# A change to a kernel

A Trainium2 kernel in raw Bass for eight cores. Each change is traced through the code before it is run; then its result is given, and at the end why.

## The inputs

From the reference program:

~~~python
D_MODEL = 2048
BATCH = 8
SEQ = 2048
DEPTH = 1
MIX_WIDTH = D_MODEL
POOL_WIDTH = D_MODEL // 2
POOL_WINDOWS = (2, 4, 8, 16)
POOL_GROUP = POOL_WIDTH // len(POOL_WINDOWS)
RET_WIDTH = MIX_WIDTH - POOL_WIDTH
RET_HEADS = 4
RET_HEAD_DIM = RET_WIDTH // RET_HEADS
RET_CHUNK = 128
ROPE_BASE = 10000.0
D_FF = -(-8 * D_MODEL // (3 * 256)) * 256
IN_WIDTH = POOL_WIDTH + 4 * RET_WIDTH
N_MOD = 6
EPS = 1e-6
kernel_name = 'hybrid_pool_retention_encoder_block'
def setup_inputs(seed: int = 0) -> dict:
    key = jax.random.key(seed)
    ks = jax.random.split(key, 20)
    f32 = jnp.float32
    L = DEPTH
    def nrm(k, shape, fan_in):
        return jax.random.normal(k, shape, f32) * (fan_in ** -0.5)
    base = np.log(-np.log(1.0 - 2.0 ** (-5.0 - np.arange(RET_HEADS)))).astype(np.float32)
    return {
        'x': jax.random.normal(ks[0], (BATCH, SEQ, D_MODEL), f32),
        'c': jax.random.normal(ks[1], (BATCH, D_MODEL), f32),
        'w_ada': nrm(ks[2], (L, D_MODEL, N_MOD * D_MODEL), D_MODEL),
        'b_ada': 0.02 * jax.random.normal(ks[3], (L, N_MOD * D_MODEL), f32),
        'norm1_g': 1.0 + 0.02 * jax.random.normal(ks[4], (L, D_MODEL), f32),
        'w_in': nrm(ks[5], (L, D_MODEL, IN_WIDTH), D_MODEL),
        'pool_w': nrm(ks[6], (L, len(POOL_WINDOWS), POOL_GROUP, POOL_GROUP), POOL_GROUP),
        'pool_scale': 1.0 + 0.02 * jax.random.normal(ks[7], (L, POOL_WIDTH), f32),
        'ret_decay_fwd': jnp.asarray(base)[None, :] + 0.05 * jax.random.normal(ks[8], (L, RET_HEADS), f32),
        'ret_decay_bwd': jnp.asarray(base)[None, :] + 0.05 * jax.random.normal(ks[9], (L, RET_HEADS), f32),
        'w_out': nrm(ks[10], (L, MIX_WIDTH, D_MODEL), MIX_WIDTH),
        'norm2_g': 1.0 + 0.02 * jax.random.normal(ks[11], (L, D_MODEL), f32),
        'w_gate': nrm(ks[12], (L, D_MODEL, D_FF), D_MODEL),
        'w_up': nrm(ks[13], (L, D_MODEL, D_FF), D_MODEL),
        'w_down': nrm(ks[14], (L, D_FF, D_MODEL), D_FF),
        'final_g': 1.0 + 0.02 * jax.random.normal(ks[15], (D_MODEL,), f32),
    }
~~~

## The kernel

This version passes the check below. Parts that the changes do not touch are left out, as marked.

~~~python
import numpy as np
import concourse.bass as bass
import concourse.mybir as mybir
from concourse.bass_utils import run_bass_kernel_spmd
F32 = mybir.dt.float32
BF16 = mybir.dt.bfloat16
U8 = mybir.dt.uint8
ALU = mybir.AluOpType
AF = mybir.ActivationFunctionType
AX = mybir.AxisListType
S = 2048
D = 2048
KC = 16
DFF = 5632
NFC = 44
NCH = 16
NH = 4
DH = 256
EPS = 1e-6
NCORES = 8
NDS = 6
NJP = NFC // 2
LN16 = -2.772588722239781
class Tally:
    def __init__(self, nc):
        self.nc = nc
        self.handle = {}
        self.count = {}
        self.value = {}
        self.final = False
    def sem(self, name):
        if name not in self.handle:
            self.handle[name] = self.nc.alloc_semaphore(name)
        return self.handle[name]
    def done(self, name, *event, by=1):
        h = self.sem(name)
        self.count[name] = self.count.get(name, 0) + by
        if event:
            if self.final:
                assert self.value[event] == (name, self.count[name]), event
            else:
                assert event not in self.value, event
                self.value[event] = (name, self.count[name])
        return h, by
    def landed(self, name, *event):
        return self.done(name, *event, by=16)
    def at(self, *event):
        if not self.final:
            return None, 1
        name, v = self.value[event]
        return self.handle[name], v
class Waits:
    def __init__(self, e):
        self.e = e
        self.top = {}
    def wait_ge(self, sem, v):
        if self.top.get(id(sem), 0) < v:
            self.top[id(sem)] = v
            self.e.wait_ge(sem, v)
class Count:
    def wait_ge(self, *a, **k):
        return self
    then_inc = matmul = transpose = activation = tensor_copy = tensor_tensor = tensor_scalar = wait_ge
    scalar_tensor_tensor = reciprocal = reduce_sum = memset = dma_start = wait_ge
class Arena:
    def __init__(self, nc, nbytes):
        self.t = nc.alloc_sbuf_tensor("arena", [128, nbytes], U8)
        self.n = nbytes
        self.off = 0
    def take(self, n):
        o = self.off
        self.off += (n + 63) // 64 * 64
        assert self.off <= self.n, f"SBUF arena overflow {self.off}>{self.n}"
        return o
    def at(self, off, shape, dtype, parts=128):
        esz = 2 if dtype == BF16 else 4
        ne = int(np.prod(shape))
        assert off + ne * esz <= self.n
        ap = self.t[0:parts, off:off + ne * esz].bitcast(dtype)
        if len(shape) == 2:
            ap = ap.rearrange("p (a b) -> p a b", b=shape[1])
        elif len(shape) == 3:
            ap = ap.rearrange("p (a b c) -> p a b c", b=shape[1], c=shape[2])
        return ap
    def alloc(self, shape, dtype, parts=128):
        esz = 2 if dtype == BF16 else 4
        return self.at(self.take(int(np.prod(shape)) * esz), shape, dtype, parts)
def v256(ap):
    return ap.rearrange("p (a b) -> p a b", b=256)
def v512(ap):
    return ap.rearrange("p (a b) -> p a b", b=512)
WIN_ORDER = [("p", 3), ("p", 2), ("p", 1), ("p", 0)] + [(c, h) for h in range(NH) for c in ("k", "v", "q", "g")]
WIN_BASE = {"p": 0, "q": 1024, "k": 2048, "v": 3072, "g": 4096}
WIN_SLOT = ["W0", "W1", "A0", "W1", "A0", "W0", "W1", "A0", "W0", "W1", "A0", "W0", "W1", "A0", "W0", "W1", "A0", "W0", "W1", "A0"]
SHIFT_SLOT = ["W2", "A1", "KVa", "KVb", "W2", "A1", "KVa", "W2"]
LANES = [(v, col) for v in (3, 4, 2) for col in range(KC)]
WO_ORDER = (0, 1, 3, 2, 4, 5, 6, 7)
GU_SEQ = [(0, 0), (0, 2), (0, 3), (1, 0), (1, 2), (1, 3), (0, 1), (1, 1)] + [(jp, tt) for jp in range(2, NJP) for tt in range(4)]
class Plan:
# ... lines 100 to 128 left out
    def add(self, *step):
        self.steps.append(step)
    def bank(self, b, *emptied_by):
        prior, self.freed[b] = self.freed[b], emptied_by
        return prior
    def stat(self, *used_by):
        s_ = self.nstat % 16
        self.nstat += 1
        prior, self.stat_used[s_] = self.stat_used.get(s_), used_by
        return s_, prior
    def grp(self, key, tile):
        g = self.ngrp
        self.ngrp += 1
        self.slab_end[key] = ("grp", g)
        self.tile_end[tile] = ("grp", g)
        return g, g % 3, self.bank(g % 3, "ev", g)
    def mod_slab(self, v, cb, bank):
        self.add("mod", v, cb, bank, self.bank(bank, "modT", v) if cb == 0 else None)
    def ada_load(self):
        if self.nada < 8:
            self.add("adaload", self.nada)
            self.nada += 1
    def lane_load(self):
        if self.nlane < len(LANES):
            self.add("laneload", self.nlane)
            self.nlane += 1
    def mod_jobs(self):
        for cb in range(8):
            self.mod_slab(0, cb, 3)
            if cb != 3:
                self.ada_load()
            yield
        for i in range(len(LANES)):
            self.add("laneA", i)
            yield
            self.add("laneB", i)
            self.lane_load()
            yield
    def mod_step(self):
        if self.nmod < 8 + 2 * len(LANES):
            next(self.jobs)
            self.nmod += 1
    def xload(self, m):
        self.add("xload", m)
    def norm(self, m):
        self.add("nrm", m, *self.stat("xn", m))
    def xtr(self, m):
        if m < NCH:
            self.add("xtr", m, self.bank(4, "hT", m, 0), self.bank(5, "hT", m, 1))
    def norm_ahead(self, m):
        if m < NCH:
            self.norm(m)
            if m + 4 < NCH:
                self.xload(m + 4)
    def prefetch(self, upto):
        while self.nwin < min(upto, len(WIN_ORDER)):
            self.add("winload", self.nwin)
            self.nwin += 1
    def pool_group(self, gi, fc, tt):
        g, b, fr = self.grp(("p", gi), tt)
        self.grp_of["p", gi, fc, tt] = g
        self.add("pgrp", gi, fc, tt, g, b, fr)
    def pool_win(self, gi, fc):
        for part in range(max(1, gi) if gi != 1 else 2):
            self.add("pwin", gi, fc, part)
            yield
    def pool_lin(self, gi):
        for tt in range(4):
            k = self.nstg
            self.nstg += 1
            bk = [4 + (2 * (k + 1) + dc) % 4 for dc in range(2)]
            self.add("plin", gi, tt, k, bk, [self.bank(bk[dc], "plev", gi, tt, dc) for dc in range(2)])
            yield
    def tables(self):
        self.add("tab0")
        for h in range(NH):
            for item in range(5):
                self.add("tab", h, item)
                yield
# ... lines 208 to 230 left out
        after = {0: (4,), 1: (5,), 2: (6, 7)}
# ... lines 232 to 258 left out
        def stream_a():
            yield from self.pool_win(3, 1)
            yield from self.pool_lin(3)
            self.add("pwload", 1)
            yield from self.pool_win(2, 0)
            yield from self.pool_win(2, 1)
            yield from self.pool_lin(2)
            self.add("pwload", 0)
        sa_ = stream_a()
        order = [(1, fc, tt) for fc in range(2) for tt in range(4)] + [(0, fc, tt) for tt in range(4) for fc in range(2)]
        for i, (gi, fc, tt) in enumerate(order):
# ... lines 270 to 291 left out
        for tt in range(4):
# ... lines 293 to 296 left out
    def cs_load(self):
        if self.ncs < 8 * NH:
            self.add("csload", self.ncs)
        self.ncs += 1
    def rope(self, c, h):
        for tt in range(4):
            i = self.nrope
            self.nrope += 1
            self.rope_of[i] = (c, h, tt)
            self.add("ropeA", c, h, tt, i, *self.grp((c, h), tt))
            yield
            self.add("ropeB", c, h, tt, i, *self.grp((c, h), tt))
            self.cs_load()
            yield
    def vals(self, h):
        for n2 in range(NCH // 2):
            g = self.grp(("v", h), n2 // 2)
            self.v_grp[h, n2] = g[0]
            self.add("vgrp", h, n2, *g)
            yield
    def gates(self, h):
        for tt in range(4):
            for fc in range(2):
                g = self.grp(("g", h), tt)
                self.g_grp[h, tt] = g[0]
                self.add("ggrp", h, tt, fc, *g)
                yield
    def flush(self):
        while self.late:
            self.add(*self.late.pop(0))
    def k_tr(self, h, ns_, dirn):
        j = (ns_[0] // 2) % 2
        self.add("ktr", h, ns_, dirn, self.bank(7, "kdt", h, dirn, ns_[-1]), self.kdt_used.get(j))
        for n in ns_:
            self.cast_of[h, dirn, n, "kdt"] = ("kdt", h, dirn, ns_[-1])
    def k_delta(self, h, n, dirn, first, bank):
        i = self.ns32
        self.ns32 += 1
        self.s32_of[i] = (h, dirn, n)
        self.add("kdelta", h, n, dirn, first, bank, i, self.cast_of[h, dirn, n, "kdt"], self.bank(bank, "S", i))
        self.kdt_used[(n // 2) % 2] = ("kdmm", h, dirn, n)
        self.late.append(("kcast", h, n, dirn, i))
    def bchain(self, h):
        prev = None
        for pr in [(14, 15), (12, 13), (10, 11), (8, 9), (6, 7), (4, 5), (2, 3), (1,), None]:
            if prev is not None:
                for q_, n in enumerate(sorted(prev, reverse=True)):
                    self.k_delta(h, n, "b", n == NCH - 1, 6 - q_)
            if pr is not None:
                self.k_tr(h, pr, "b")
                prev = pr
            else:
                self.k_tr(h, (0, 1), "f")
            yield
# ... lines 351 to 399 left out
        def stream_b():
            for gi in (1, 0):
                yield from self.pool_win(gi, 0)
                yield from self.pool_win(gi, 1)
                for _ in range(2):
                    yield
                yield from self.pool_lin(gi)
        def both(a, b):
            for g in (a, b):
                for _ in g:
                    yield
# ... lines 411 to 432 left out
        def out_round():
            if not self.live:
                return
            self.flush()
            if next(self.ocons, "end") == "end":
                self.live = False
# ... lines 439 to 484 left out
    def norm2_b(self, m, half, b, direct):
        self.direct[m] = direct
        self.add("n2tr", m, half, b, direct, self.bank(b, "h2e", m, half))
    def ring_load(self, kind, key):
        k = len(self.ring)
        self.ring.append(key)
        self.add("ringload", k, kind, key)
        return k
# ... lines 493 to 496 left out
        def lanes():
            for cb in range(8):
                k = self.ring_load("ada", ("ada5", cb))
                for t_ in range(2):
                    self.add("glane", 2 * cb + t_, k, t_)
                    self.ring_end[k] = ("modT", 5, 2 * cb + t_)
                    yield
        gl = lanes()
        loaded = {0: None}
        for q_, (jp, tt) in enumerate(GU_SEQ):
# ... lines 507 to 534 left out
                    self.add("bcast", 5, [(0, self.bank(0, "bc", 5, 0)), (4, self.bank(4, "bc", 5, 1)),
                                          (0, self.bank(0, "bc", 5, 2)), (4, self.bank(4, "bc", 5, 3))])
                if jq == 1:
                    self.add("fgload")
        assert ndown == 4 * NDS
        self.act_at = {(tt, jp): q_ for q_, (jp, tt) in enumerate(GU_SEQ)}
    def down(self):
        self.add("xoload", 0)
        for tt in range(4):
            if tt < 3:
                for g_ in range(NDS):
                    self.add("chload", tt + 1, g_, None)
            for db in range(4):
                bo = 4 - 4 * (db % 2)
                last = tt == 3 and db == 3
                fr = [self.bank(bo + m, "dne", tt, db, m) for m in range(4)]
                if last:
                    for jg in range(NDS):
                        self.add("lastload", jg)
                    for m in range(4):
                        self.add("dnlast", m, bo, fr[m])
                        self.add("fin", tt, db, m, bo)
                        self.add("finm", tt, m, *self.stat("fo", tt, m))
                else:
                    for jg in range(NDS):
                        k = self.ring_load("down", ("down", db, jg, tt))
                        self.ring_end[k] = ("dnmm", tt, db, jg)
                        self.add("dn", tt, db, jg, k, bo, fr if jg == 0 else None)
                    for m in range(4):
                        self.add("fin", tt, db, m, bo)
            if tt < 3:
                for m in range(4):
                    self.add("finm", tt, m, *self.stat("fo", tt, m))
                self.add("xoload", tt + 1)
def build_nc():
    nc = bass.Bass("TRN2", target_bir_lowering=False)
    def din(name, shape, dt=F32):
        return nc.dram_tensor(name, shape, dt, kind="ExternalInput").ap()
    x = din("x", [S, D])
    cT = din("cT", [128, KC])
    crow = din("crow", [D])
    w_ada = din("w_ada", [48, 128, 4096])
    b_ada = din("b_ada", [128, 6 * KC])
    g1n = din("g1n", [128, KC])
    g2n = din("g2n", [128, KC])
    fgr = din("fg", [D])
    w_in = din("w_in", [20, 128, 4096])
    pool_w = din("pool_w", [4, 256, 256])
    pscale = din("pscale", [128, 8])
    decay = din("decay", [128, 8])
    w_out = din("w_out", [8, 128, 4096])
    w_gate = din("w_gate", [22, 128, 4096])
    w_up = din("w_up", [22, 128, 4096])
    w_down = din("w_down", [4, 128, NFC * 512])
    cs = din("cs", [4, 128, 1024])
    cmat = din("cmat", [128, 514])
    edge = din("edge", [128, 64])
    identf = din("identf", [128, 128])
    out = nc.dram_tensor("out", [S, D], F32, kind="ExternalOutput").ap()
    catT = nc.dram_tensor("catT", [8, 128, KC - 2, 256], BF16).ap()
    wsc = nc.dram_tensor("wsc", [4 * NDS, 128, 4096], BF16).ap()
    x1d = nc.dram_tensor("x1d", [S, D], F32).ap()
    h2d = nc.dram_tensor("h2d", [NCH, 128, KC * 128], BF16).ap()
    actd = nc.dram_tensor("actd", [4, 128, NFC * 512], BF16).ap()
    ar = Arena(nc, 207 * 1024)
    PS = [nc.alloc_psum_tensor(f"ps{i}", [128, 512], F32) for i in range(8)]
    PSB = [p[:, :].bitcast(BF16) for p in PS]
# ... lines 602 to 635 left out
    L = S + 16
    LB = (L * 4 + 63) // 64 * 64
# ... lines 638 to 691 left out
    fg_bc = ar.at(o_hT + 7 * 8192, (D,), F32)
# ... lines 693 to 697 left out
    xo = [ar.at(o_, (D,), F32) for o_ in (o_x1, o_x1 + 8192, o_x1 + 16384, o_KV0)]
    junk5 = ar.at(o_X + 12288, (512,), BF16)
    plan = Plan()
    T = Tally(nc)
    done, landed, at = T.done, T.landed, T.at
    g_last = plan.slab_end["g", NH - 1]
    def st(s_, i):
        return stat[:, 4 * s_ + i:4 * s_ + i + 1]
    def nslab(jg):
        return min(8, NFC - jg * 8)
    def gu_slab(which, ld):
        return v256(pre[which] if ld is None else wo[ld[which] % 5])
    def tensor(e):
        w = Waits(e)
        def group(key, g, b, fr, fc, tt):
            if fr:
                w.wait_ge(*at(*fr))
            w.wait_ge(*at("win", *key))
            sl = v256(slab[WIN_SLOT[WIN_ORDER.index(key)]])
            for kc in range(KC):
                ins = e.matmul(PS[b][:, :], lhsT=sl[:, kc, fc * 128:(fc + 1) * 128], rhs=hT[tt][:, kc, :],
                               start=(kc == 0), stop=(kc == KC - 1))
            ins.then_inc(*done("pe", "grp", g))
        def shifted(tt):
            w.wait_ge(*at("sh", tt, 14))
            w.wait_ge(*at("sh", tt, 15))
# ... lines 724 to 915 left out
    def scalar(e):
        w = Waits(e)
        for kind, *a in plan.steps:
# ... lines 919 to 936 left out
            elif kind == "pgrp":
# ... lines 938 to 941 left out
                u = (3 - gi) % 2 * 2 + fc
                e.activation(out=upad[u][:, 8 + tt * 512:8 + (tt + 1) * 512], in_=PS[b][:, :], func=AF.Copy).then_inc(*done("act", "ev", g))
            elif kind == "plin":
                gi, tt, k, bk, _ = a
# ... lines 946 to 948 left out
                for dc in range(2):
                    w.wait_ge(*at("plmm", gi, tt, dc))
                    col = gi * 2 + dc
                    e.activation(out=stg[k % 2][:, :, dc, :], in_=PS[bk[dc]][:, :].rearrange("p (a b) -> p a b", b=256),
                                 func=AF.Copy, scale=psc_sb[:, col:col + 1]).then_inc(*done("act", "plev", gi, tt, dc))
            elif kind == "tab0":
                w.wait_ge(*at("dec"))
                e.activation(out=lg, in_=dec_sb, func=AF.Exp).then_inc(*done("act", "lg0"))
                w.wait_ge(*at("lg"))
                e.activation(out=cdec, in_=lg, func=AF.Exp, scale=128.0).then_inc(*done("act", "cdec"))
            elif kind == "tab":
                h, item = a
# ... lines 961 to 966 left out
                else:
                    o, i_ = kd[:, 4 * (item - 3) + h:4 * (item - 3) + h + 1], tm[:, 0:1]
                e.activation(out=o, in_=i_, func=AF.Exp).then_inc(*done("act", "tab", h, item))
            elif kind == "cact":
                w.wait_ge(*at("cin"))
                w.wait_ge(*at("modmm", 0, 7))
                e.activation(out=c_bc, in_=c_in, func=AF.Silu).then_inc(*done("act", "cbc"))
            elif kind == "shift":
                t, = a
                w.wait_ge(*at("modT", 0))
                w.wait_ge(*at(*plan.pool_tile_end[t]))
                for kc in range(2, KC, 3):
                    e.activation(out=hT[t][:, kc, :], in_=hT[t][:, kc, :], func=AF.Identity, bias=b1[:, kc:kc + 1]).then_inc(*done("act", "sh", t, kc))
            elif kind == "vgrp":
                h, n2, g, b, _ = a
# ... lines 982 to 986 left out
                e.activation(out=vtok[h % 2][:, n2 * 2:n2 * 2 + 2, :], in_=PS[b][:, :].rearrange("p (a b) -> p a b", b=256),
                             func=AF.Copy).then_inc(*done("act", "ev", g))
            elif kind == "ggrp":
                h, tt, fc, g, b, _ = a
# ... lines 991 to 993 left out
                else:
                    w.wait_ge(*at("ot", h - 1, NCH - 1))
                e.activation(out=sgT[:, fc, tt * 512:(tt + 1) * 512], in_=PS[b][:, :], func=AF.Silu).then_inc(*done("act", "ev", g))
            elif kind == "ktr":
                h, ns_, dirn, _, used = a
# ... lines 999 to 1006 left out
                e.activation(out=kdt2[(ns_[0] // 2) % 2][:, c0:c1], in_=PSB[7][:, c0:c1], func=AF.Copy,
                             scale=kd[:, col:col + 1]).then_inc(*done("act", "kdt", h, dirn, ns_[-1]))
            elif kind == "kcast":
                h, n, dirn, i = a
# ... lines 1011 to 1017 left out
                else:
                    if h > 0:
                        w.wait_ge(*at("omm", h - 1, n - 1))
                    o = Sb_all[:, n - 1, :]
                e.activation(out=o, in_=S32[i % 2], func=AF.Copy).then_inc(*done("act", "cast", h, dirn, n))
            elif kind == "outmm":
                h, n, s_, prior, _ = a
# ... lines 1025 to 1029 left out
                elif h > 0:
                    w.wait_ge(*at("otr", h - 1, NCH - 2 + n))
                e.activation(out=retn[n % 2], in_=PS[5][:, 0:256], func=AF.Square, accum_out=st(s_, 0)).then_inc(*done("act", "oss", h, n))
                w.wait_ge(*at("oss", h, n))
                e.activation(out=st(s_, 1), in_=st(s_, 0), func=AF.Sqrt, scale=1.0 / DH, bias=epsb).then_inc(*done("act", "osd", h, n))
            elif kind == "outnorm":
                h, n, s_ = a
                w.wait_ge(*at("ors", h, n))
                e.activation(out=retn[n % 2], in_=PS[5][:, 0:256], func=AF.Copy, scale=st(s_, 2)).then_inc(*done("act", "retn", h, n))
            elif kind == "bcast":
                v, banks = a
                w.wait_ge(*at(*g_last))
                for q_, (b, _) in enumerate(banks):
                    w.wait_ge(*at("bcmm", v, q_))
                    e.activation(out=g1_bc[:, q_ * 512:(q_ + 1) * 512], in_=PS[b][:, :], func=AF.Copy).then_inc(*done("act", "bc", v, q_))
            elif kind == "n2":
                m, s_, prior = a
# ... lines 1047 to 1049 left out
                w.wait_ge(*at("modT", *LANES[-1]))
                e.activation(out=junk, in_=x1[m % 3], func=AF.Square, accum_out=st(s_, 0)).then_inc(*done("act", "n2ss", m))
                w.wait_ge(*at("n2ss", m))
                e.activation(out=st(s_, 1), in_=st(s_, 0), func=AF.Sqrt, scale=1.0 / D, bias=epsb).then_inc(*done("act", "n2sd", m))
            elif kind == "n2tr":
                m, half, b, direct, _ = a
# ... lines 1056 to 1063 left out
                        o = (h2T[m // 4][:, m % 4] if direct else h2m)[:, kc, :]
                        ins = e.activation(out=o, in_=PSB[b][:, kc * 128:(kc + 1) * 128], func=AF.Identity, scale=a2[:, kc:kc + 1], bias=b2[:, kc:kc + 1])
                        if kc < 7:
                            ins.then_inc(*done("act"))
                        else:
                            ins.then_inc(*done("act", "h2e", m, 0))
            elif kind == "cact4":
                w.wait_ge(*at("cin4"))
                e.activation(out=c_bc, in_=c_in4, func=AF.Silu).then_inc(*done("act", "cbc4"))
            elif kind == "gu":
                q_, jp, tt, ld, sl = a
                for jj in range(2):
                    w.wait_ge(*at("gumm", q_, jj, 0))
                    if q_ > 0:
                        w.wait_ge(*at("am", q_ - 1, jj))
                    else:
                        w.wait_ge(*at("xn2", NCH - 2))
                        w.wait_ge(*at("x1st", NCH - 2))
                    e.activation(out=sgt[jj], in_=PS[sl[jj][0]][:, :], func=AF.Silu).then_inc(*done("act", "sg", q_, jj))
            elif kind == "fin":
                tt, db, m, bo = a
                w.wait_ge(*at("xof", tt, db, m))
                if tt or db or m:
                    w.wait_ge(*at("fss", *divmod(((tt * 4 + db) * 4 + m - 1) // 4, 4), (m - 1) % 4))
                e.activation(out=junk5, in_=xo[m][:, db * 512:(db + 1) * 512], func=AF.Square,
                             accum_out=ssq[:, m * 4 + db:m * 4 + db + 1]).then_inc(*done("act", "fss", tt, db, m))
            elif kind == "finm":
                tt, m, s_, prior = a
                w.wait_ge(*at("fsum", tt, m))
                e.activation(out=st(s_, 1), in_=st(s_, 0), func=AF.Sqrt, scale=1.0 / D, bias=epsb).then_inc(*done("act", "fsd", tt, m))
    def vector(e):
        w = Waits(e)
        def lane_half(fl, i, half):
            sl = slice(half * 1024, half * 1024 + 1024)
            return e.scalar_tensor_tensor(out=fl[:, sl], in0=fl[:, sl], scalar=1.0, in1=c_bc[:, sl], op0=ALU.mult, op1=ALU.mult,
                                          accum_out=macc[:, i % 2, half:half + 1])
        def lane_sum(v, col, i):
            return e.scalar_tensor_tensor(out=modT[:, v, col:col + 1], in0=macc[:, i % 2, 0:1], scalar=macc[:, i % 2, 1:2],
                                          in1=bT[:, v, col:col + 1], op0=ALU.add, op1=ALU.add)
        def pool_part(gi, fc, part):
            up = upad[(3 - gi) % 2 * 2 + fc]
            buf = (sa, sb)
            if part == 0:
                for tt in range(4):
                    w.wait_ge(*at("ev", plan.grp_of["p", gi, fc, tt]))
                if gi < 3 or fc > 0:
                    w.wait_ge(*at("pooled", *((gi, 0) if fc else (gi + 1, 1))))
                e.tensor_tensor(out=sa[:, 1:L], in0=up[:, 0:L - 1], in1=up[:, 1:L], op=ALU.add).then_inc(*done("dve", "win", gi, fc, 0))
            cur, lo = 0, 1
            for i, sh in enumerate((1, 2, 4)[:gi]):
                nlo = lo + sh
                hi = L - nlo
                if part == (1, 1, 2)[i]:
                    w.wait_ge(*at("win", gi, fc, i))
                    e.tensor_tensor(out=buf[1 - cur][:, nlo:hi], in0=buf[cur][:, nlo - sh:hi - sh], in1=buf[cur][:, nlo + sh:hi + sh],
                                    op=ALU.add).then_inc(*done("dve", "win", gi, fc, i + 1))
                cur, lo = 1 - cur, nlo
            if part == (0, 1, 1, 2)[gi]:
                cu, po = buf[cur], pooledT[:, fc, :]
                w.wait_ge(*at("win", gi, fc, gi))
                if gi < 3:
                    w.wait_ge(*at("plmm", gi + 1, 3, 1))
                e.scalar_tensor_tensor(out=po, in0=cu[:, 8:8 + S], scalar=1.0 / (2 << gi), in1=up[:, 8:8 + S],
                                       op0=ALU.mult, op1=ALU.subtract).then_inc(*done("dve", "pooled0", gi, fc))
                w.wait_ge(*at("edge"))
                for sd, c0 in ((0, 8), (1, S)):
                    ev = etmp[:, sd * 8:sd * 8 + 8]
                    e.tensor_tensor(out=ev, in0=cu[:, c0:c0 + 8], in1=edge_sb[:, gi, sd, :], op=ALU.mult).then_inc(*done("dve", "edged", gi, fc, sd))
                    w.wait_ge(*at("edged", gi, fc, sd))
                    e.tensor_tensor(out=po[:, c0 - 8:c0], in0=ev, in1=up[:, c0:c0 + 8],
                                    op=ALU.subtract).then_inc(*(done("dve", "pooled", gi, fc) if sd else done("dve")))
        for kind, *a in plan.steps:
# ... lines 1136 to 1145 left out
            elif kind == "nrm":
                m, s_, _ = a
                w.wait_ge(*at("xsd", m))
                e.reciprocal(out=st(s_, 2), in_=st(s_, 1)).then_inc(*done("dve", "xrs", m))
                w.wait_ge(*at("xrs", m))
                if m >= 3:
                    w.wait_ge(*at("xT", m - 3, 1))
                e.tensor_scalar(out=xh[m % 3], in0=xt[m % 4], scalar1=st(s_, 2), scalar2=None, op0=ALU.mult).then_inc(*done("dve", "xn", m))
            elif kind == "xtr":
                m = a[0]
# ... lines 1156 to 1159 left out
            elif kind == "a1":
                w.wait_ge(*at("modT", 1))
                w.wait_ge(*at("g1n"))
                e.scalar_tensor_tensor(out=a1, in0=modT[:, 1, :], scalar=1.0, in1=g1n_sb, op0=ALU.add, op1=ALU.mult).then_inc(*done("dve", "a1"))
            elif kind == "scale":
                t, = a
                w.wait_ge(*at("a1"))
                w.wait_ge(*at("hT", 4 * t + 3, 1))
                for kc in range(KC):
                    if kc % 3 != 2:
                        e.tensor_scalar(out=hT[t][:, kc, :], in0=hT[t][:, kc, :], scalar1=a1[:, kc:kc + 1], scalar2=None,
                                        op0=ALU.mult).then_inc(*done("dve", "sc", t, kc))
            elif kind == "pgrp":
                gi, fc, tt, g, b, _ = a
# ... lines 1174 to 1179 left out
            elif kind == "tab0":
                w.wait_ge(*at("lg0"))
                e.tensor_scalar(out=lg, in0=lg, scalar1=-1.0, scalar2=None, op0=ALU.mult).then_inc(*done("dve", "lg"))
            elif kind == "tab":
                h, item = a
# ... lines 1185 to 1191 left out
                if item == 0:
                    e.tensor_scalar(out=tm[:, 0:128], in0=cm[:, 0:128], scalar1=lf, scalar2=LN16, op0=ALU.mult, op1=ALU.add).then_inc(*done("dve", "taba", h))
                    w.wait_ge(*at("taba", h))
                    ins = e.scalar_tensor_tensor(out=tm[:, 0:128], in0=cm[:, 128:256], scalar=lb, in1=tm[:, 0:128], op0=ALU.mult, op1=ALU.add)
# ... lines 1196 to 1222 left out
            elif kind == "ropeA":
# ... lines 1224 to 1228 left out
                else:
                    w.wait_ge(*at("roped", *plan.rope_of[i - 1]))
                e.tensor_tensor(out=rt[0], in0=PS[b][:, :], in1=csb[i % 2][:, 0, :], op=ALU.mult).then_inc(*done("dve"))
                e.tensor_tensor(out=rt[1], in0=PS[b][:, :], in1=csb[i % 2][:, 1, :], op=ALU.mult).then_inc(*done("dve", "ev", g))
            elif kind == "ropeB":
                c, h, tt, i, g, b, _ = a
# ... lines 1235 to 1243 left out
                elif c == "q":
                    w.wait_ge(*at("smm", h - 1, NCH - 1))
                e.tensor_tensor(out=rt[2], in0=PS[b][:, :], in1=csb[i % 2][:, 1, :], op=ALU.mult).then_inc(*done("dve", "rope2", i))
                w.wait_ge(*at("rope2", i))
                e.tensor_tensor(out=dst[:, 0, sl], in0=rt[0], in1=rt[2], op=ALU.subtract).then_inc(*done("dve", "rope3", i))
                w.wait_ge(*at("rope3", i))
                e.tensor_tensor(out=rt[2], in0=PS[b][:, :], in1=csb[i % 2][:, 0, :], op=ALU.mult).then_inc(*done("dve", "ev", g))
                w.wait_ge(*at("ev", g))
                e.tensor_tensor(out=dst[:, 1, sl], in0=rt[1], in1=rt[2], op=ALU.add).then_inc(*done("dve", "roped", c, h, tt))
            elif kind == "kdelta":
# ... lines 1254 to 1259 left out
                else:
                    col = h if dirn == "f" else 4 + h
                    w.wait_ge(*at("S", i - 1))
                    e.scalar_tensor_tensor(out=S32[i % 2], in0=S32[(i - 1) % 2], scalar=cdec[:, col:col + 1], in1=PS[b][:, :],
                                           op0=ALU.mult, op1=ALU.add).then_inc(*done("dve", "S", i))
            elif kind == "scores":
                h, n, _ = a
# ... lines 1267 to 1272 left out
                w.wait_ge(*at("roped", "q", h, n // 4))
                e.tensor_tensor(out=PTm[n % 2], in0=PS[4][:, 0:128], in1=DmT[:, h, :], op=ALU.mult).then_inc(*done("dve", "PTm", h, n))
                e.tensor_tensor(out=qfb[n % 2], in0=qT[:, :, ns].unsqueeze(1).to_broadcast([128, 2, 2, 128]),
                                in1=rowfb[:, h].unsqueeze(2).to_broadcast([128, 2, 2, 128]), op=ALU.mult).then_inc(*done("dve", "qfb", h, n))
            elif kind == "outnorm":
                h, n, s_ = a
                w.wait_ge(*at("osd", h, n))
                e.reciprocal(out=st(s_, 2), in_=st(s_, 1)).then_inc(*done("dve", "ors", h, n))
            elif kind == "outtr":
                h, n, _ = a
                ns = slice(n * 128, (n + 1) * 128)
                w.wait_ge(*at("otr", h, n))
                w.wait_ge(*at("ev", plan.g_grp[h, n // 4]))
                r4 = (n // 2) % 3
                if h == NH - 1:
# ... lines 1288 to 1296 left out
                e.tensor_tensor(out=dst, in0=PSB[3][:, 0:256].rearrange("p (a b) -> p a b", b=128), in1=sgT[:, :, ns],
                                op=ALU.mult).then_inc(*done("dve", "ot", h, n))
            elif kind == "a2":
                w.wait_ge(*at("modT", 4, KC - 1))
                w.wait_ge(*at("g2n"))
                e.scalar_tensor_tensor(out=a2, in0=modT[:, 4, :], scalar=1.0, in1=g2n_sb, op0=ALU.add, op1=ALU.mult).then_inc(*done("dve", "a2"))
            elif kind == "wout":
                m, db, k, b, _ = a
# ... lines 1305 to 1308 left out
                if k >= 2:
                    w.wait_ge(*at("x1f", (k - 2) // 4, (k - 2) % 4))
                e.tensor_tensor(out=tmpA[k % 2], in0=PS[b][:, :], in1=g1_bc[:, ds_], op=ALU.mult).then_inc(*done("dve", "wo", m, db))
                w.wait_ge(*at("wo", m, db))
                e.tensor_tensor(out=x1[m % 3][:, ds_], in0=x1[m % 3][:, ds_], in1=tmpA[k % 2], op=ALU.add).then_inc(*done("dve", "x1f", m, db))
            elif kind == "n2late":
                m, s_ = a
                w.wait_ge(*at("n2sd", m))
                e.reciprocal(out=st(s_, 2), in_=st(s_, 1)).then_inc(*done("dve", "n2rs", m))
                w.wait_ge(*at("n2rs", m))
                if m >= 2:
                    w.wait_ge(*at("n2tr", m - 2, 1))
                else:
                    w.wait_ge(*at(*g_last))
                e.tensor_scalar(out=xh[m % 2], in0=x1[m % 3], scalar1=st(s_, 2), scalar2=None, op0=ALU.mult).then_inc(*done("dve", "xn2", m))
            elif kind == "n2tr":
                m, half, b, direct, _ = a
# ... lines 1326 to 1340 left out
            elif kind == "gu":
                q_, jp, tt, ld, sl = a
                ai = q_ % 6
                for jj in range(2):
# ... lines 1345 to 1348 left out
                    else:
                        w.wait_ge(*at("x1st", NCH - 1 if ai < 4 else NCH - 2))
                        w.wait_ge(*at("xn2", NCH - 1))
                    e.tensor_tensor(out=ast[ai][:, jj, :], in0=PS[sl[jj][0] + 1][:, :], in1=sgt[jj], op=ALU.mult).then_inc(*done("dve", "am", q_, jj))
            elif kind == "glane":
                i, k, t_ = a
# ... lines 1355 to 1357 left out
                if i >= 2:
                    w.wait_ge(*at("modT", 5, i - 2))
                for half in range(2):
                    lane_half(fl, i, half).then_inc(*done("dve", "glane", i, half))
                w.wait_ge(*at("glane", i, 1))
                lane_sum(5, i, i).then_inc(*done("dve", "modT", 5, i))
            elif kind == "fin":
                tt, db, m, bo = a
                ds_ = slice(db * 512, (db + 1) * 512)
                k = (tt * 4 + db) * 4 + m
                if tt == 3 and db == 3:
                    w.wait_ge(*at("dnlastmm", m))
                else:
                    w.wait_ge(*at("dnmm", tt, db, NDS - 1))
                w.wait_ge(*at("bc", 5, 3))
                w.wait_ge(*at("xo", tt, m))
                if k >= 2:
                    w.wait_ge(*at("xof", (k - 2) // 16, (k - 2) // 4 % 4, (k - 2) % 4))
                e.tensor_tensor(out=tmpA[k % 2], in0=PS[bo + m][:, :], in1=g2_bc[:, ds_], op=ALU.mult).then_inc(*done("dve", "dne", tt, db, m))
                w.wait_ge(*at("dne", tt, db, m))
                e.tensor_tensor(out=xo[m][:, ds_], in0=xo[m][:, ds_], in1=tmpA[k % 2], op=ALU.add).then_inc(*done("dve", "xof", tt, db, m))
            elif kind == "finm":
                tt, m, s_, prior = a
                w.wait_ge(*at("fss", tt, 3, m))
                w.wait_ge(*at(*prior))
                e.reduce_sum(out=st(s_, 0), in_=ssq[:, m * 4:m * 4 + 4], axis=AX.X).then_inc(*done("dve", "fsum", tt, m))
                w.wait_ge(*at("fsd", tt, m))
                e.reciprocal(out=st(s_, 2), in_=st(s_, 1)).then_inc(*done("dve", "frs", tt, m))
                w.wait_ge(*at("fg"))
                w.wait_ge(*at("frs", tt, m))
                e.scalar_tensor_tensor(out=xo[m], in0=xo[m], scalar=st(s_, 2), in1=fg_bc, op0=ALU.mult, op1=ALU.mult).then_inc(*done("dve", "fo", tt, m))
    def gpsimd(e):
        w = Waits(e)
        for kind, *a in plan.steps:
            if kind == "sc1load":
                cb, = a
                e.dma_start(out=SC1[cb], in_=w_ada[8 + cb]).then_inc(*landed(f"dt{cb}" if cb < 7 else "dW2", "ada", 1, cb))
            elif kind == "adaload":
                cb, = a
                n_ = SHIFT_SLOT[cb]
                if cb in (0, 4, 7):
                    w.wait_ge(*at("modmm", 1, 7) if cb == 0 else at("modmm", 0, 0 if cb == 4 else 4))
                elif cb == 1:
                    w.wait_ge(*at("xT", 14, 1))
                    w.wait_ge(*at("xsd", 15))
                elif cb == 5:
                    w.wait_ge(*at("modmm", 0, 1))
                elif cb == 6:
                    w.wait_ge(*at("modmm", 0, 2))
                else:
                    w.wait_ge(*at("xn", 12 if cb == 2 else 13))
                e.dma_start(out=slab[n_], in_=w_ada[cb]).then_inc(*landed("d" + n_, "ada", 0, cb))
            elif kind == "laneload":
                i, = a
                v, col = LANES[i]
                if i >= 3:
                    w.wait_ge(*at("lane1", i - 3))
                else:
                    w.wait_ge(*at("modmm", 0, 7))
                e.dma_start(out=lane[i % 3], in_=w_ada[v * 8 + col // 2][:, (col % 2) * 2048:(col % 2) * 2048 + 2048]).then_inc(*landed(f"dln{i % 3}", "lane", i))
            elif kind == "winload":
# ... lines 1419 to 1483 left out
    def sync(e):
        w = Waits(e)
        for kind, *a in plan.steps:
# ... lines 1487 to 1571 left out
            elif kind == "fgload":
                w.wait_ge(*at("womm", NCH - 1, 3))
                e.dma_start(out=fg_bc, in_=fgr.partition_broadcast(128)).then_inc(*landed("dfg", "fg"))
            elif kind == "gu":
                q_, jp, tt, _, _ = a
                w.wait_ge(*at("am", q_, 1))
                e.dma_start(out=actd[tt][:, jp * 1024:(jp + 1) * 1024], in_=ast[q_ % 6].rearrange("p a b -> p (a b)")).then_inc(*landed(f"dast{q_ % 6}", "act", q_))
            elif kind == "chload":
                tt, g_, q_ = a
                s_ = tt % 2
                n = nslab(g_) * 512
                if q_ is not None:
                    w.wait_ge(*at("gumm", q_, 1, 1))
                elif tt == 1:
                    w.wait_ge(*at("gumm", len(GU_SEQ) - 1, 1, 1))
                else:
                    w.wait_ge(*at("dnmm", tt - 2, 3, g_))
                for jp in range(4 * g_, min(4 * g_ + 4, NJP)):
                    w.wait_ge(*at("act", plan.act_at[tt, jp]))
                e.dma_start(out=chunk[s_][g_][:, 0:n], in_=actd[tt][:, g_ * 4096:g_ * 4096 + n]).then_inc(*landed(f"dch{s_}{g_}", "ch", tt, g_))
            elif kind == "xoload":
                tt, = a
                for m in range(4):
                    r0 = (tt * 4 + m) * 128
                    if tt == 0:
                        for q_ in range(len(GU_SEQ) - 6, len(GU_SEQ)):
                            w.wait_ge(*at("act", q_))
                        w.wait_ge(*at("gumm", len(GU_SEQ) - 1, 1, 1))
                    else:
                        w.wait_ge(*at("out", tt - 1, m))
                    w.wait_ge(*at("x1st", tt * 4 + m))
                    e.dma_start(out=xo[m], in_=x1d[r0:r0 + 128, :]).then_inc(*landed(f"dxo{m}", "xo", tt, m))
            elif kind == "finm":
                tt, m = a[0], a[1]
                r0 = (tt * 4 + m) * 128
                w.wait_ge(*at("fo", tt, m))
                e.dma_start(out=out[r0:r0 + 128, :], in_=xo[m]).then_inc(*landed(f"dout{m}", "out", tt, m))
        for m in range(4):
            w.wait_ge(*at("out", 3, m))
    for program in (tensor, scalar, vector, gpsimd, sync):
        program(Count())
    T.final = True
    T.count = {}
    with nc.Block() as blk:
        @blk.tensor
        def _(e):
            tensor(e)
        @blk.scalar
        def _(e):
            scalar(e)
        @blk.vector
        def _(e):
            vector(e)
        @blk.gpsimd
        def _(e):
            gpsimd(e)
        @blk.sync
        def _(e):
            sync(e)
    return nc
def _consts():
    half = 128
    inv = (1.0 / (np.float32(10000.0) ** np.linspace(0.0, 1.0, half, dtype=np.float32))).astype(np.float32)
    ang = (np.arange(S, dtype=np.float32)[:, None] * inv[None, :]).astype(np.float32)
    cs = np.stack([np.cos(ang).T, np.sin(ang).T], axis=1).astype(np.float32)
    cs = np.ascontiguousarray(cs.reshape(128, 2, 4, 512).transpose(2, 0, 1, 3)).reshape(4, 128, 1024)
    j = np.arange(128)[:, None]
    i = np.arange(128)[None, :]
    cm = np.zeros((128, 514), np.float32)
# ... lines 1641 to 1655 left out
_NC_CACHE = {}
# ... lines 1657 to 1691 left out
~~~

## The check

Each version is built for the chip and then run in the instruction-level simulator with its race detector on. The run must end, and the outputs must be finite and agree with the reference within bounds. A version can fail by a data race, a semaphore race, a deadlock, NaN or inf, wrong values, a read of memory that it has not written, or a refusal by the build. The simulator fills memory that was never written with NaN and refuses most reads of bytes that still belong to an earlier tile. The race detector takes semaphore waits and drains, with what follows from them, as order. Queue order serves between TensorE's matmuls and transposes, except in the row-tile case below; on another engine it does not order a compute instruction's write after an earlier compute instruction's read, whatever the distance. It also counts as data races, when nothing orders them, two engines on one PSUM bank and 32-partition quadrant, reads included; two matmuls from different row tiles of one tiling mode into one bank and quadrant; and two Pool instructions in which different Q7 cores both read or both write the same 16 partitions, the cores being counted from each operand's start partition. A wait on an engine's compute instruction covers its earlier compute instructions. Most reads of SBUF or PSUM bytes last written under another tensor's name are refused, padding included.

## Change 1, to the kernel above

~~~diff
--- before.py
+++ after.py
@@ -562,6 +562,8 @@
                         self.add("dn", tt, db, jg, k, bo, fr if jg == 0 else None)
                     for m in range(4):
                         self.add("fin", tt, db, m, bo)
+                        if tt == 3 and db == 2:
+                            self.add("gain", m)
             if tt < 3:
                 for m in range(4):
                     self.add("finm", tt, m, *self.stat("fo", tt, m))
@@ -1091,6 +1093,10 @@
                 tt, m, s_, prior = a
                 w.wait_ge(*at("fsum", tt, m))
                 e.activation(out=st(s_, 1), in_=st(s_, 0), func=AF.Sqrt, scale=1.0 / D, bias=epsb).then_inc(*done("act", "fsd", tt, m))
+                if tt == 3:
+                    w.wait_ge(*at("gained", m))
+                    w.wait_ge(*at("frs", tt, m))
+                    e.activation(out=xo[m][:, 0:1024], in_=xo[m][:, 0:1024], func=AF.Copy, scale=st(s_, 2)).then_inc(*done("act", "foA", m))
     def vector(e):
         w = Waits(e)
         def lane_half(fl, i, half):
@@ -1385,7 +1391,19 @@
                 e.reciprocal(out=st(s_, 2), in_=st(s_, 1)).then_inc(*done("dve", "frs", tt, m))
                 w.wait_ge(*at("fg"))
                 w.wait_ge(*at("frs", tt, m))
-                e.scalar_tensor_tensor(out=xo[m], in0=xo[m], scalar=st(s_, 2), in1=fg_bc, op0=ALU.mult, op1=ALU.mult).then_inc(*done("dve", "fo", tt, m))
+                if tt < 3:
+                    e.scalar_tensor_tensor(out=xo[m], in0=xo[m], scalar=st(s_, 2), in1=fg_bc, op0=ALU.mult, op1=ALU.mult).then_inc(*done("dve", "fo", tt, m))
+                else:
+                    e.scalar_tensor_tensor(out=xo[m][:, 1536:2048], in0=xo[m][:, 1536:2048], scalar=st(s_, 2), in1=fg_bc[:, 1536:2048],
+                                           op0=ALU.mult, op1=ALU.mult).then_inc(*done("dve", "foC", m))
+                    w.wait_ge(*at("gained", m))
+                    e.tensor_scalar(out=xo[m][:, 1024:1536], in0=xo[m][:, 1024:1536], scalar1=st(s_, 2), scalar2=None,
+                                    op0=ALU.mult).then_inc(*done("dve", "fo", tt, m))
+            elif kind == "gain":
+                m, = a
+                w.wait_ge(*at("fss", 3, 2, m))
+                w.wait_ge(*at("fg"))
+                e.tensor_tensor(out=xo[m][:, 0:1536], in0=xo[m][:, 0:1536], in1=fg_bc[:, 0:1536], op=ALU.mult).then_inc(*done("dve", "gained", m))
     def gpsimd(e):
         w = Waits(e)
         for kind, *a in plan.steps:
@@ -1604,10 +1622,16 @@
             elif kind == "finm":
                 tt, m = a[0], a[1]
                 r0 = (tt * 4 + m) * 128
-                w.wait_ge(*at("fo", tt, m))
-                e.dma_start(out=out[r0:r0 + 128, :], in_=xo[m]).then_inc(*landed(f"dout{m}", "out", tt, m))
+                if tt < 3:
+                    w.wait_ge(*at("fo", tt, m))
+                    e.dma_start(out=out[r0:r0 + 128, :], in_=xo[m]).then_inc(*landed(f"dout{m}", "out", tt, m))
+                else:
+                    for c0, c1, ev in ((1536, 2048, ("foC", m)), (1024, 1536, ("fo", 3, m)), (0, 1024, ("foA", m))):
+                        w.wait_ge(*at(*ev))
+                        e.dma_start(out=out[r0:r0 + 128, c0:c1], in_=xo[m][:, c0:c1]).then_inc(*landed(f"dout{m}", "out", 3, m, c0))
         for m in range(4):
-            w.wait_ge(*at("out", 3, m))
+            for c0 in (1536, 1024, 0):
+                w.wait_ge(*at("out", 3, m, c0))
     for program in (tensor, scalar, vector, gpsimd, sync):
         program(Count())
     T.final = True
~~~

### Trace

1. The hunks, in order.
 - `Plan.down`: after each `fin` with `tt == 3 and db == 2`, a step `("gain", m)` is added, m = 0..3.
 - `scalar`, `finm`: for tt = 3, an ACT Copy scales `xo[m][:, 0:1024]` in place by `st(s_, 2)`, after `gained` and `frs`; event `foA` on semaphore `act`.
 - `vector`, `finm`: tt < 3 is unchanged. For tt = 3, columns 1536:2048 get scale and gain (`foC`), then 1024:1536 get scale only (`fo`).
 - `vector`, `gain`: columns 0:1536 of `xo[m]` are multiplied by `fg_bc`, event `gained`.
 - `sync`, `finm`: for tt = 3, three DMAs per m in place of one, all on `dout{m}`, with events `("out", 3, m, c0)`.
 - `sync`, tail: three waits per m in place of one.

2. Plan order for tt = 3. At db = 2 the steps run fin(0), gain(0), fin(1), gain(1), fin(2), gain(2), fin(3), gain(3). At db = 3 they run six `lastload`, then dnlast(m), fin(3,3,m), finm(m) for each m. The dispatch is by `kind`, and the printed branches of the other engines have none for `gain`, so they skip it. Parts of those chains are left out, so an unseen branch of that name cannot be excluded, though nothing printed suggests one.

3. Can `gain` overwrite data that ACT still needs for the square sum? ACT's `fin` reads `xo[m][:, db*512:(db+1)*512]` for `fss`. Columns 0:1536 are read by fss(3,0,m), fss(3,1,m) and fss(3,2,m). The gain opens with `w.wait_ge(*at("fss", 3, 2, m))`, and a wait on an ACT instruction covers ACT's earlier ones. So the squares use the values before the gain, and no ACT read remains on those columns.

4. Is the gain's input complete? Its read of columns 0:1536 follows DVE writes xof(3,0,m), xof(3,1,m) and xof(3,2,m). The Trainium skill says that a Vector read after a Vector write needs a semaphore. ACT waited for `at("xof", tt, db, m)` before fss(3,2,m), so the gain's wait carries that order. `fg_bc` is covered by `at("fg")`, which is loaded by `fgload` during the gate/up phase, under the same name as before.

5. Does gain(0) block the queue? It waits for fss(3,2,0). ACT's `fin` for (3,2,0) needs xof(3,2,0), which DVE issued one step earlier, and the previous fss, k = 55. For m = 3 the pattern is the same. DVE then goes to fin(3,2,1). No circle arises; only a short stall.

6. DVE's fin(3,3,m) writes `xo[m][:, 1536:2048]`, which the gain (0:1536) does not touch. It reads `tmpA` and PSUM as before, so the gain adds no hazard there.

7. The cross-engine chain in finm(3,m). DVE: waits fss(3,3,m), does `fsum`, waits `fsd`, does `frs`, waits `frs`, does `foC`, waits `gained`, does `fo`. ACT: waits `fsum`, does `fsd`, waits `gained` (DVE, far earlier), waits `frs`, does `foA`. DVE needs only `fss(3,3,m)` and `fsd` from ACT, which precede ACT's waits on `frs`. There is no cycle. For m = 0, ACT then proceeds to fin(3,3,1), which needs xof(3,3,1); DVE reaches it after `fo`, without waiting for `foA`. Also free.

8. Three in-place writers of `xo[m]`: ACT on 0:1024, DVE on 1024:1536 and 1536:2048. The ranges are disjoint. ACT's read of 0:1024 follows the gain's write by `at("gained", m)`. DVE's `fo` reads gained columns after its own wait. `foC` reads columns written by xof(3,3,m), ordered through fss(3,3,m), which also ends ACT's read of them.

9. Values. Columns 0:1024: x·g, then ·r by ACT. Columns 1024:1536: x·g, then ·r by DVE. Columns 1536:2048: x·r·g in one instruction. All fp32, each column gets both factors once. `func=AF.Copy, scale=` with a per-partition pointer is the form used at `outnorm`, so the operand is legal, and everything lies in SBUF.

10. Stat slot lifetime. The slot is released by `("fo", tt, m)`, but for tt = 3 ACT also reads `st(s_, 2)` in `foA`, which `fo` does not cover. Would a later user overwrite it? The ring has 16 slots, and finm(3,0) to finm(3,3) are the last four `stat` calls in `down`, so no slot comes round again. It closes.

11. Event bookkeeping. `("foC", m)`, `("foA", m)` and `("gained", m)` are each made once per m. `("fo", 3, m)` still exists once. `xoload` uses `("out", tt - 1, m)` with tt ≤ 3, so only out(0..2, m), which still have that shape. The `out(3, m)` event is gone, and its only printed use, the tail, is changed with it.

12. The output DMAs. Per m, `dout{m}` counts 16, 32, 48 for tt = 0, 1, 2. `xoload(1..3)` waits for each of these before reloading `xo[m]`, and the next `finm` on that slot follows from that load, so each earlier DMA had the semaphore to itself. For tt = 3 the values become 64 (c0 = 1536), 80 (c0 = 1024) and 96 (c0 = 0).

13. Can more than one of those be in flight? In the loop, `sync` does `w.wait_ge(*at(*ev))` on `foC`, then `fo`, then `foA`, and issues a DMA after each. No wait on `dout{m}` stands between them. The first, of 256 KiB, may still be moving when the second is issued one short DVE instruction later. The DMAs read disjoint columns and write disjoint parts of `out`, so the data are safe.

14. Who can satisfy the waits at the tail? `for c0 in (1536, 1024, 0): w.wait_ge(*at("out", 3, m, c0))` gives wait ≥ 64, ≥ 80, ≥ 96 on `dout{m}`. `Waits` drops none, since the values rise. By then all three DMAs of that m have been issued. The semaphore stands at 48 before them and each adds 16. The wait for 64 is meant for the 1536 piece, yet the 1024 or 0 piece can supply the increments. The Trainium skill's DMA page says completion is not FIFO per issuing engine, and that two DMAs in flight on one semaphore can let a wait pass on the other's engine completions. So the waits for 64 and 80 can be met by different increments. Only the wait for 96 is unambiguous.

15. Does the wait for 96 following in the same queue repair that? It makes the kernel's end correct, since all 48 increments are then in. It does not order the three increments before the earlier waits of 64 and 80, which remain waits that different increments can meet. That is the named semaphore race, independent of the final values. The printed per-slot semaphores elsewhere (`dxo{m}`, `dln{i % 3}`) keep one name per buffer, so nothing printed supplies an ordering for this new sharing.

16. Weighing. Data order, operands, values and deadlock close at steps 3 to 11. What remains is `dout{m}` with three unordered DMAs and intermediate waits at 64 and 80. The structure is there on every schedule. The doubt is whether the detector treats DMAs of one issuing queue as ordered in completion; the skill gives no such order. The forecast is a semaphore race on `dout0`, the first of the four.

Verdict before the run: it fails with a semaphore race (chance of passing: 10 in 100).

### Result

The version failed with a semaphore race.

~~~text
SemaphoreRace: SP (I-22649) waits for semaphore $206 dout0 >= 64, which can be met by SP (I-22626) (incremented it to 64) and also by SP (I-22630) (incremented it to 96): on hardware the wait may pass after either.
~~~

## Trying a fix

Steps 13 to 15 found it: I-22649 is the tail's wait for 64 on `dout0`, I-22626 the c0 = 1536 piece and I-22630 the c0 = 0 piece, which ends at 96. The repair waits only for the sum of all three pieces.

~~~diff
--- before.py
+++ after.py
@@ -1631,6 +1631,5 @@
                         e.dma_start(out=out[r0:r0 + 128, c0:c1], in_=xo[m][:, c0:c1]).then_inc(*landed(f"dout{m}", "out", 3, m, c0))
         for m in range(4):
-            for c0 in (1536, 1024, 0):
-                w.wait_ge(*at("out", 3, m, c0))
+            w.wait_ge(*at("out", 3, m, 0))
     for program in (tensor, scalar, vector, gpsimd, sync):
         program(Count())
~~~

The event with c0 = 0 is the last issued on each `dout{m}`, so the tail waits for 96, which counts every increment whichever DMA lands first. The earlier waits for 16, 32 and 48 each precede the next DMA on that semaphore. No count or space changes, and the three pieces stay separate. A second fault behind the first is possible in left-out lines, but steps 3 to 11 hold in the printed ones. Chance of passing: 94 in 100.

The patched version passed the check.

The run confirms that one wait for 96 on each `dout{m}` satisfies the check; the patched version was not run on a chip. The patch removes the reported fault, because the waits that different increments could meet are gone. On a chip both versions end only once each `dout{m}` has reached 96, so the patch quiets the check and does not change what the kernel does. It adds no order and gives up nothing: the end still waits for all three pieces, and they may still overlap. A separate semaphore per piece would be another place to mend.

## Why change 1 failed

The rule that decides the case is on the Trainium skill's DMA page: completion is not FIFO per issuing engine, and two DMAs in flight on one semaphore can fill each other's count. Before the change each m had one output DMA per tt, and `xoload` waited for it before the next, so every count on `dout{m}` had one possible source.

On a chip no harm follows from the printed lines: the failing version also waits for 96 last, and nothing is read or reused between the waits. Only the checker objects (not run on a chip).

The trace in hindsight. The forecast before the run was right. Steps 12 to 14 decided it, and they hold. Recounted, 48 + 16 × 3 = 96 holds, as does k = 55 in step 5. The result settles step 16's doubt for this wait: the increments of these DMAs of one issuing queue on one semaphore are not taken as ordered, and `dout0` is the semaphore named. The patched version leaves every compute line alone and passed, so the closures of steps 3 to 11 stand in the simulator. Step 2 rested partly on left-out lines, for whether an unseen `gain` branch exists; the pass speaks against a harmful one. No second fault was named.

To carry over. When one DMA is split into several on one semaphore, check every wait on it. A wait for a partial count is safe if each increment that it does not count is ordered after that wait, or after the increments that it counts. Here `sync` waits between the issues, but only for compute events and not for the earlier piece, so the later pieces are ordered after neither and only the wait for the full total is unambiguous.
